# A change to a kernel

A Trainium2 kernel in Tile for eight cores. Each change is traced through the code before it is run; then its result is given, and at the end why.

## The inputs

From the reference program:

~~~python
D_MODEL = 1024
BATCH = 1
SEQ = 256
DEPTH = 1
DEC_BATCH = 1
DEC_SEQ = 2048
PAST_LEN = 256
GRID_W = 64
CONV_DIM = 512
CONV_WIDTH = 31
N_HEADS = 8
QK_NOPE = 64
QK_ROPE = 32
V_DIM = 64
Q_LORA = 256
KV_LORA = 128
N_EXPERTS = 16
EXPERT_FF = 512
EC_FACTOR = 2
ROPE_BASE = 10000.0
Q_BLOCK = 128
EPS = 1e-6
IN_SIZES = (2 * CONV_DIM, Q_LORA, KV_LORA, QK_ROPE, 2 * D_MODEL)
IN_COLS = sum(IN_SIZES)
IN_SPLITS = tuple(int(s) for s in np.cumsum(IN_SIZES)[:-1])
kernel_name = 'hybrid_conformer_mla_ec_moe_diffusion_step'
~~~

The reference program's inputs, by name, type and shape, before any split over the cores:

~~~text
x_prompt: bfloat16 [1, 256, 1024]
x_sample: bfloat16 [1, 2048, 1024]
cache_ckv: bfloat16 [1, 1, 256, 128]
cache_kpe: bfloat16 [1, 1, 256, 32]
c: bfloat16 [1, 1024]
c_ctx: bfloat16 [1024]
w_ada: bfloat16 [1, 1024, 6144]
b_ada: bfloat16 [1, 6144]
norm1: bfloat16 [1, 1024]
w_in: bfloat16 [1, 1024, 3488]
conv_dw: bfloat16 [1, 31, 512]
conv_dw_b: bfloat16 [1, 512]
conv_ln_g: bfloat16 [1, 512]
conv_ln_b: bfloat16 [1, 512]
w_conv_out: bfloat16 [1, 512, 1024]
q_norm: bfloat16 [1, 256]
w_qb: bfloat16 [1, 256, 768]
kv_norm: bfloat16 [1, 128]
w_kvb: bfloat16 [1, 128, 1024]
w_o_mla: bfloat16 [1, 512, 1024]
w_out: bfloat16 [1, 1024, 1024]
norm2: bfloat16 [1, 1024]
w_router: bfloat16 [1, 1024, 16]
w_e_gate: bfloat16 [1, 16, 1024, 512]
w_e_up: bfloat16 [1, 16, 1024, 512]
w_e_down: bfloat16 [1, 16, 512, 1024]
final_norm: bfloat16 [1024]
~~~

## The kernel

This version passes the check below. Parts that the changes do not touch are left out, as marked.

~~~python
import numpy as np
import ml_dtypes
import concourse.bass as bass
from concourse.libnrt import PhysicalAddress
from concourse.replica_groups import get_dma_mask_from_physical, logical_to_physical_core_id
from concourse import mybir
F32 = mybir.dt.float32
F32R = mybir.dt.float32r
F16 = mybir.dt.float16
BF16 = mybir.dt.bfloat16
I32 = mybir.dt.int32
U32 = mybir.dt.uint32
AF = mybir.ActivationFunctionType
OP = mybir.AluOpType
AX = mybir.AxisListType
ALL = ("core_a", "core_b", "hbm")
GROUPS = [list(range(8))]
EPS = 1e-6
def input_shard_spec():
    return {
        "w_ada": (None, None, ALL),
        "b_ada": (None, ALL),
        "w_qb": (None, None, ALL),
        "w_kvb": (None, None, ALL),
        "w_e_gate": (None, ALL, None, None),
        "w_e_up": (None, ALL, None, None),
        "w_e_down": (None, ALL, None, None),
    }
def _tables():
    n, half = 2048, 16
    rows = n // 64
    r = np.repeat(np.arange(rows), 64).astype(np.float32)
    c = np.tile(np.arange(64), rows).astype(np.float32)
    fr = (10000.0 ** (-np.arange(0, half, 2, dtype=np.float32) / half)).astype(np.float32)
    ar, ac = r[:, None] * fr, c[:, None] * fr
    cos = np.concatenate([np.cos(ar), np.cos(ar), np.cos(ac), np.cos(ac)], 1).astype(np.float32)
    sin = np.concatenate([-np.sin(ar), np.sin(ar), -np.sin(ac), np.sin(ac)], 1).astype(np.float32)
    tok = np.concatenate([cos, sin], 1)
    return tok, np.ascontiguousarray(tok.T)
def kernel(tc, ins, outs, dbg=None):
    nc = tc.nc
    P = 128
# ... lines 43 to 67 left out
    NR = 4
# ... lines 69 to 72 left out
    caps = np.tile(np.array([256.0, 32.0], np.float32), (128, 1))
# ... lines 74 to 88 left out
    with es:
        const = es.enter_context(tc.tile_pool(name="const", bufs=1))
        dram = es.enter_context(tc.tile_pool(name="dram", bufs=1, space=bass.MemoryType.DRAM))
        ps = es.enter_context(tc.tile_pool(name="ps", bufs=4, space=bass.MemoryType.PSUM))
        wk = es.enter_context(tc.tile_pool(name="wk", bufs=2))
        arena = es.enter_context(tc.tile_pool(name="arena", bufs=1))
        def A(shape, dt, off, name):
            return arena.tile(shape, dt, name=name, offset=off)
        R2, R3, R4, R5, R6, R7, R8, R9, R10 = 55808, 88064, 103936, 112128, 122304, 135456, 144672, 149792, 157984
        def mmt(shape=None, dt=F32):
            return ps.tile(shape or [P, 512], dt, tag="mm", bufs=4, name="mmt")
        def dump(name, ap, eng=None):
            if dbg is not None and name in dbg:
                (eng or nc.sync).dma_start(dbg[name], ap)
        V, S, G, T = nc.vector, nc.scalar, nc.gpsimd, nc.tensor
        id32 = const.tile([P, P], F32, name="id32")
        id16 = const.tile([P, P], F16, name="id16")
        idbf = const.tile([P, P], BF16, name="idbf")
        vrows = const.tile([64, P], BF16, name="vrows")
# ... lines 108 to 123 left out
        dwr = const.tile([31, 512], BF16, name="dwr")
# ... lines 125 to 138 left out
        qkg = const.tile([P, 384], BF16, name="qkg")
        nc.sync.dma_start(qkg[:, 0:256], ins["q_norm"][0:1, :].broadcast_to([P, 256]))
        nc.sync.dma_start(qkg[:, 256:384], ins["kv_norm"][0:1, :].broadcast_to([P, 128]))
        rtok = const.tile([P, 3, 64], F32, name="rtok")
# ... lines 143 to 145 left out
        mask = const.tile([P, 2], F32, name="mask")
        nc.sync.dma_start(mask[:], c_msk[bass.ds(pid, 1), :, :].rearrange("o p t -> (o p) t"))
        wkv = const.tile([P, 128], BF16, name="wkv")
        nc.sync.dma_start(wkv[:], ins["w_kvb"][0])
        wqr = const.tile([P, 2, 96], BF16, name="wqr")
        nc.sync.dma_start(wqr[:], ins["w_qb"][0].rearrange("(k p) c -> p k c", p=P))
        cck = const.tile([P, 2, 128], BF16, name="cck")
        nc.sync.dma_start(cck[:], ins["cache_ckv"][0, 0].rearrange("(a p) f -> p a f", p=P))
        ckp = const.tile([P, 2, 32], BF16, name="ckp")
# ... lines 155 to 165 left out
        partS = dram.tile([2048, 1024], BF16, name="partS")
        partP = dram.tile([256, 1024], BF16, name="partP")
        zt = const.tile([P, 512], BF16, name="zt")
# ... lines 169 to 171 left out
        onesh = const.tile([P, P], F16, name="onesh")
        V.memset(onesh[:], 1.0 / 512)
        onesb = const.tile([P, P], BF16, name="onesb")
        V.memset(onesb[:], 1.0 / 512)
        epst = const.tile([P, 1], F32, name="epst")
        V.memset(epst[:], EPS)
        negh = const.tile([P, 4], F32, name="negh")
# ... lines 179 to 181 left out
        vc = const.tile([P, 64], F32, name="vc")
        V.tensor_copy(vc[:], pv[:, 0:64])
        sg = wk.tile([P, 16], F32, name="sg")
        S.activation(sg[:], vc[:, 0:16], AF.Tanh, scale=0.5)
        sl = wk.tile([P, 16], F32, name="sl")
        V.scalar_tensor_tensor(sl[:], sg[:], 1.0, vc[:, 0:16], OP.add, OP.mult)
        V.tensor_scalar(sl[:], sl[:], 0.5, None, OP.mult)
        st = const.tile([P, 8, 4], F16, name="st")
# ... lines 190 to 196 left out
        mtmp = wk.tile([P, 6, 4], F32, name="mtmp")
        V.tensor_copy(mtmp[:].rearrange("p a b -> p (a b)"), pm[:, 0:24])
        mloc = const.tile([P, 6, 2], F32, name="mloc")
        V.tensor_tensor(mloc[:], mtmp[:, :, 0:2], mtmp[:, :, 2:4], OP.add)
        V.tensor_tensor(mloc[:], mloc[:], vc[:, 24:30].unsqueeze(2).to_broadcast([P, 6, 2]), OP.add)
        mall = const.tile([P, 8, 12], F32, name="mall")
# ... lines 203 to 206 left out
        ss = const.tile([P, 4], F32, name="ss")
        V.memset(ss[:], 1.0)
        rs = const.tile([P, 4], F32, name="rs")
        xT = A([P, 8, 348], F32, R2 + 18432, "xT")
        xs = [None] * 3
        for t in (1, 0, 2):
            n = 128 if t < 2 else 92
            junk = wk.tile([P, 1024], BF16, name="junk", bufs=1)
# ... lines 215 to 221 left out
        for k in range(8):
            px = mmt()
            for t in range(3):
                n = 128 if t < 2 else 92
                T.transpose(px[:, t * 128:t * 128 + n], xs[t][0:n, k * 128:(k + 1) * 128], id32[0:n, 0:n])
            (S.copy if k % 2 else V.tensor_copy)(xT[:, k, :], px[:, 0:348])
        mv = mall[:].rearrange("p r (j w) -> p (r j) w", w=2)
        a1 = const.tile([P, 8, 2], F32, name="a1")
# ... lines 230 to 233 left out
        for k in range(8):
            htmp = wk.tile([P, 288], F32, name="htmp")
# ... lines 236 to 244 left out
        TT = ((0, 32), (32, 128), (160, 128))
        kvout = const.tile([32, 160], BF16, name="kvout")
        qs = const.tile([P, 6], F32, name="qs")
        V.memset(qs[:], 1.0)
        qr = const.tile([P, 6], F32, name="qr")
        pqs = [ps.tile([P, 512], F32, tag=tg, bufs=2, name="pq") for tg in ("o", "o", "st")]
# ... lines 251 to 254 left out
        for t, (o, n) in enumerate(TT):
# ... lines 256 to 260 left out
            junk = wk.tile([P, 1024], BF16, name="junk", bufs=1)
# ... lines 262 to 264 left out
        for t, (o, n) in enumerate(TT):
# ... lines 266 to 274 left out
            ksw = wk.tile([P, 32], F32, name="ksw")
# ... lines 276 to 289 left out
            pt3 = pt[:, 0:384].rearrange("p (b c) -> p b c", b=3)[:, :, 0:n]
            S.copy(snd[:, 0:3, o:o + n], pt3)
            S.copy(snd[64:96, 6, o:o + n], pt[0:32, 384:384 + n])
            V.tensor_tensor(snd[:, 3:6, o:o + n], pt3, snd[:, 0:3, o:o + n], OP.subtract)
            V.tensor_tensor(snd[96:128, 6, o:o + n], pt[0:32, 384:384 + n], snd[64:96, 6, o:o + n], OP.subtract)
        gat = A([P, 8, 7, 288], F16, R2, "gat")
        kvd = dram.tile([32, 8, 160], BF16, name="kvd")
# ... lines 297 to 305 left out
        dwT = const.tile([P, 4, 32], BF16, name="dwT")
        V.tensor_scalar(dwT[:, :, 0:31], pdw[:, 0:128].rearrange("p (a b) -> p a b", a=4)[:, :, 0:31], 0.5, None, OP.mult)
        hgb = const.tile([P, 8], F32, name="hgb")
# ... lines 309 to 311 left out
        dgp = dgx.enter_context(tc.tile_pool(name="dgp", bufs=1))
        dwF = wk.tile([P, 32], F32, name="dwF", bufs=1)
        V.tensor_copy(dwF[:, 0:31], dwT[:, 3, 0:31])
        for ch in range(3):
            if ch < 2:
                dg = A([P, 31, 128], BF16, (R3, R3 + 7936)[ch], f"diag{ch}")
            else:
                dg = dgp.tile([P, 31, 128], BF16, name="diag2")
# ... lines 320 to 324 left out
        for ch in (3, 0, 1, 2):
# ... lines 326 to 328 left out
            sgb = wk.tile([P, 348], F32, name="sgb", bufs=1)
# ... lines 330 to 336 left out
        def conv_dve():
            V.tensor_scalar(acc[:], vt[:, 3, 0:318], dwF[:, 0:1], vc[:, 33:34], OP.mult, OP.add)
            for tap in range(1, 30):
                V.scalar_tensor_tensor(acc[:], vt[:, 3, tap:tap + 318], dwF[:, tap:tap + 1], acc[:], OP.mult, OP.add)
            for (a, n, d) in ((0, 32, 0), (62, 256, 32)):
                V.scalar_tensor_tensor(cv[:, 3, d:d + n], vt[:, 3, 30 + a:30 + a + n], dwF[:, 30:31], acc[:, a:a + n], OP.mult, OP.add)
            G.tensor_copy(cvh[:, 3, :], cv[:, 3, :])
        def conv_taps():
            for ch in range(3):
                pc = ps.tile([P, 512], F32, tag="o", bufs=2, name="pc")
                for tap in range(31):
                    T.matmul(pc[:, 0:318], diags[ch][:, tap, :], vt[:, ch, tap:tap + 318], start=(tap == 0), stop=(tap == 30))
                    if tap % 4 == 3:
                        yield
                S.activation(cv[:, ch, 0:32], pc[:, 0:32], AF.Identity, bias=vc[:, 30 + ch:31 + ch])
                S.activation(cv[:, ch, 32:288], pc[:, 62:318], AF.Identity, bias=vc[:, 30 + ch:31 + ch])
                V.tensor_copy(cvh[:, ch, :], cv[:, ch, :])
                yield
# ... lines 355 to 378 left out
        mrow = const.tile([P, 2, 48], F32, name="mrow")
        V.tensor_copy(mrow[:], mv.rearrange("p g w -> p w g"))
        t2 = wk.tile([P, 2, 8], F32, name="t2")
# ... lines 382 to 387 left out
        mr = const.tile([96, P], F32, name="mr")
        V.tensor_copy(mr[:], pr[0:96, 0:128])
        mr16 = const.tile([96, P], F16, name="mr16")
        V.tensor_copy(mr16[:], pr[0:96, 0:128])
        mdram = dram.tile([2, 48, P], F32, name="mdram")
        nc.sync.dma_start(mdram[:].rearrange("w g p -> (w g) p"), mr[:])
        mdram16 = dram.tile([2, 48, P], F16, name="mdram16")
        nc.sync.dma_start(mdram16[:].rearrange("w g p -> (w g) p"), mr16[:])
        wq = const.tile([P, 2, 128], BF16, name="wq")
        V.tensor_copy(wq[:, :, 0:96], wqr[:])
        for b in range(4):
            V.tensor_copy(wq[:, :, 96 + b * 8:104 + b * 8], wqr[:, :, 64 + (b ^ 1) * 8:72 + (b ^ 1) * 8])
        KA = A([97, 2560], F32R, 0, "KA")
        QA = A([97, 2304], F32R, 10240, "QA")
        ckT = A([P, 256], BF16, 19456, "ckT")
        ckP = A([P, 2, 8, 32], F16, 19968, "ckP")
        VA = A([P, 20, 128], F16, R8, "VA")
        V.tensor_copy(KA[96:97, :], onesh[96:97, 0:1].to_broadcast([1, 2560]))
        V.tensor_scalar(KA[96:97, :], KA[96:97, :], 512.0, None, OP.mult)
        G.memset(VA[:, :, 64:128], 1.0)
        id32r = const.tile([P, P], F32R, name="id32r")
        V.tensor_copy(id32r[:], id32[:])
        one1 = const.tile([P, 1], F32, name="one1")
        V.memset(one1[:], 1.0)
        pck = mmt([P, 1024], BF16)
        for a in range(2):
            T.transpose(pck[:, a * 128:(a + 1) * 128], cck[:, a, :], idbf[:])
            T.transpose(pck[0:32, 256 + a * 128:384 + a * 128], ckp[:, a, :], idbf[:])
        V.tensor_copy(ckT[:], pck[:, 0:256])
        S.copy(KA[64:96, 0:256], pck[0:32, 256:512])
        pk = mmt()
        T.matmul(pk[0:64, 0:256], wkv[:, 0:64], ckT[:], start=True, stop=True)
        S.copy(KA[0:64, 0:256], pk[0:64, 0:256])
        for h in range(2):
            G.tensor_copy(ckP[:, h, :, :], gat[:, :, 2 + 3 * h, 0:32])
        def cpr(h, a=0, n=256):
            return ckP[:, h, :, :].rearrange("p a b -> p (a b)")[:, a:a + n]
        QS = QA[:, 0:2048].rearrange("p (b r t) -> p r b t", b=4, r=8)
        selk = const.tile([P, 32], F16, name="selk")
        for h in range(2):
            G.tensor_copy(selk[64 + 32 * h:96 + 32 * h, :], id16[64 + 32 * h:96 + 32 * h, 64 + 32 * h:96 + 32 * h])
        def build_k(m):
            pk = mmt()
            if m < 4:
                n, c0 = 512, 256 + 512 * m
                srcs = [gat[:, 2 * m:2 * m + 2, 2 + 3 * h, 32:288] for h in range(2)]
                pe_ = gat[64:128, 2 * m:2 * m + 2, 6, 32:288]
            else:
                n, c0 = 256, 2304
                srcs = [cpr(h) for h in range(2)]
                pe_ = gat[64:128, :, 6, 0:32]
            for h in range(2):
                T.matmul(pk[0:64, 0:n], wkv[:, 0:64], srcs[h], start=(h == 0), stop=(h == 1))
            T.matmul(pk[64:96, 0:n], selk[64:128, :], pe_, start=True, stop=True)
            S.copy(KA[0:96, c0:c0 + n], pk[0:96, 0:n])
        def build_q(m):
            pq = mmt()
            n = 512 if m < 4 else 256
            i = 0
            for h in range(2):
                for kc in range(2):
                    rhs = gat[:, 2 * m:2 * m + 2, 3 * h + kc, 32:288] if m < 4 else gat[:, :, 3 * h + kc, 0:32]
                    T.matmul(pq[:, 0:n], wq[:, kc, :], rhs, start=(i == 0), stop=(i == 3))
                    i += 1
            if m < 4:
                for r in range(2):
                    S.copy(QS[0:64, 2 * m + r, :, :], pq[0:64, r * 256:r * 256 + 256].rearrange("p (b t) -> p b t", b=4))
                qm = wk.tile([P, 512], F32, name="qm", bufs=1)
                V.tensor_tensor(qm[64:128, :], pq[64:128, :], rfeat[64:128, m * 512:m * 512 + 512], OP.mult)
                for r in range(2):
                    qm4 = qm[:, r * 256:r * 256 + 256].rearrange("p (b t) -> p b t", b=4)
                    V.tensor_tensor(QS[64:96, 2 * m + r, :, :], qm4[64:96], qm4[96:128], OP.add)
            else:
                S.copy(QA[0:96, 2048:2304], pq[0:96, 0:256])
        def build_v(g):
            pvv = mmt()
            cnt = 8 if g < 2 else 4
            for i in range(cnt):
                ch = g * 8 + i
                if ch < 2:
                    lhs = ckT[:, ch * 128:(ch + 1) * 128]
                elif ch < 18:
                    r, hf = (ch - 2) // 2, (ch - 2) % 2
                    lhs = gat[:, r, 2, 32 + hf * 128:160 + hf * 128]
                else:
                    lhs = cpr(0, (ch - 18) * 128, 128)
                T.matmul(pvv[:, i * 64:(i + 1) * 64], lhs, wkv[:, 64:128], start=True, stop=True)
            (V.tensor_copy if g else S.copy)(VA[:, g * 8:g * 8 + cnt, 0:64], pvv[:, 0:cnt * 64].rearrange("p (a b) -> p a b", a=cnt))
        cg = A([P, 8, 288], F16, R7, "cg")
        ga = A([P, 8, 288], F16, R7 + 4608, "ga")
        def gate(j):
            pg = mmt()
            for k in range(8):
                T.matmul(pg[:, 0:288], winG[:, k, j * 128:128 + j * 128], hh[:, k, 30:318], start=(k == 0), stop=(k == 7))
            S.activation((cg if j < 8 else ga)[:, j % 8, :], pg[:, 0:288], AF.Tanh, scale=0.5)
        def wco_unit(j):
            pg = mmt()
            for k in range(4):
                T.matmul(pg[:, 0:288], wco[:, k, j * 128:(j + 1) * 128], cs[:, k, :], start=(k == 0), stop=(k == 3))
            V.scalar_tensor_tensor(cg[:, j, :], cg[:, j, :], 1.0, pg[:, 0:288], OP.add, OP.mult)
        def kvq():
            for m in range(4):
                build_k(m)
                yield
                build_q(m)
                yield
            build_k(4)
            yield
            build_q(4)
            yield
            for m in range(3):
                build_v(m)
                yield
        def gates():
            for j in range(16):
                gate(j)
                yield
        def wcos():
            for j in range(8):
                wco_unit(j)
                yield
        def chain(*gens):
            for g in gens:
                yield from g
        def merge(*streams):
            live = [[g, n, 0] for g, n in streams]
            while live:
                st_ = min(live, key=lambda z: z[2] / z[1])
                try:
                    next(st_[0])
                    st_[2] += 1
                except StopIteration:
                    live.remove(st_)
        def take(g, n):
            for _ in range(n):
                try:
                    next(g)
                except StopIteration:
                    return
                yield
        def view(t_, a, t):
            o, n = TT[t]
            return t_[:, a * o:a * o + a * n].rearrange("p (a f) -> p a f", a=a)
        def pass1(b):
            tiles = range(16, 18) if b == 4 else range(4 * b, 4 * b + 4)
            keysets = [(2304, 256)] if b == 4 else [(i * 512, 512 if i < 4 else 256) for i in range(5)]
            for z in tiles:
                mx = wk.tile([P, 5], F32, name="mx", bufs=3)
                for i, (k0, n) in enumerate(keysets):
                    p1 = mmt()
                    T.matmul(p1[:, 0:n], QA[0:96, z * 128:z * 128 + 128], KA[0:96, k0:k0 + n], start=True, stop=True)
                    V.tensor_reduce(mx[:, i:i + 1], p1[:, 0:n], AX.X, OP.max)
                    yield
                V.tensor_reduce(Z[:, z, 96:97], mx[:, 0:len(keysets)], AX.X, OP.max, negate=True)
            n = 128 * len(tiles)
            pz = mmt()
            for i, z in enumerate(tiles):
                T.matmul(pz[0:97, i * 128:(i + 1) * 128], Z[:, z, :], id16[:], start=True, stop=True)
            S.copy(QA[96:97, b * 512:b * 512 + n], pz[96:97, 0:n])
            yield
        def pass2(b, odst):
            chunks = range(18, 20) if b == 4 else range(18)
            n = 256 if b == 4 else 512
            po = ps.tile([P, 512], F32, tag="o", bufs=2, name="po")
            pend = []
            def pv(last):
                ch, pe, first = pend.pop(0)
                T.matmul(po[:, 0:n], VA[:, ch, :], pe[:, 0:n], start=first, stop=last)
            for i, ch in enumerate(chunks):
                pS = ps.tile([P, 512], F32, tag="st", bufs=2, name="pS")
                T.matmul(pS[:, 0:n], KA[:, ch * 128:(ch + 1) * 128], QA[:, b * 512:b * 512 + n], start=True, stop=True)
                pe = wk.tile([P, 512], F16, name="pe", bufs=4)
                S.activation(pe[:, 0:n], pS[:, 0:n], AF.Exp)
                pend.append((ch, pe, i == 0))
                if len(pend) > 1:
                    pv(False)
                yield
            pv(True)
            yield
            epi.append(epilogue(b, n, po, odst))
        def epilogue(b, n, po, odst):
            nq = n // 128
            srow = wk.tile([65, 512], F32, name="srow", bufs=1)
            S.copy(srow[64:65, 0:n], po[64:65, 0:n])
            yield
            pr_ = mmt()
            for i in range(nq):
                T.matmul(pr_[:, i:i + 1], srow[64:65, i * 128:(i + 1) * 128], one1[64:65, 0:1], start=True, stop=True)
            rc4 = wk.tile([P, 4], F32, name="rc4")
            V.reciprocal(rc4[:, 0:nq], pr_[:, 0:nq])
            rrep = wk.tile([P, 4, 64], F32R, name="rrep", bufs=1)
            V.tensor_copy(rrep[:, 0:nq, :], rc4[:, 0:nq].unsqueeze(2).to_broadcast([P, nq, 64]))
            yield
            pb_ = mmt()
            for i in range(nq):
                T.matmul(pb_[0:64, i * 128:(i + 1) * 128], rrep[:, i, :], id32r[:], start=True, stop=True)
            rc = wk.tile([64, 512], F32, name="rc", bufs=1)
            S.copy(rc[:, 0:n], pb_[0:64, 0:n])
            V.tensor_tensor(odst, po[0:64, 0:n].rearrange("p (a b) -> p a b", a=8), rc[:, 0:n].rearrange("p (a b) -> p a b", a=8), OP.mult)
            yield
        def exchange_o(t):
            src, dst = view(osb, 8, t), view(oal, 8, t)
            with tc.collective(replica_groups=GROUPS, shared_outs=[dst], sems=1) as cc:
                (s0,) = cc.sems
                inc = cc.remote_dma_broadcast_einops(dst, src, remote_sem=s0, rearrange="R p S f -> S p R f")
                cc.wait_inc(s0, inc, acquire=[dst])
        def tail(t):
            o, n = TT[t]
            w = 1 if t == 0 else 0
            o8, o4 = view(oal, 8, t), view(oap, 4, t)
            o8 = o8.rearrange("p (k two) f -> p two k f", two=2)
            V.tensor_copy(o4[0:64], o8[:, 0])
            V.tensor_copy(o4[64:128], o8[:, 1])
            for g in range(2):
                pa = mmt()
                for j in range(4):
                    for k in range(4):
                        T.matmul(pa[:, j * 128:j * 128 + n], wo[:, k, (4 * g + j) * 128:(4 * g + j + 1) * 128], o4[:, k, :], start=(k == 0), stop=(k == 3))
                aog = wk.tile([P, 4, 128], F32, name="aog", bufs=1)
                p3 = pa[:].rearrange("p (b c) -> p b c", b=4)[:, :, 0:n]
                V.scalar_tensor_tensor(aog[:, :, 0:n], ga[:, 4 * g:4 * g + 4, o:o + n], 1.0, p3, OP.add, OP.mult)
                V.tensor_tensor(mix[:, 4 * g:4 * g + 4, o:o + n], aog[:, :, 0:n], cg[:, 4 * g:4 * g + 4, o:o + n], OP.add)
                yield
            yield
            junk = wk.tile([P, 1024], BF16, name="junk", bufs=1)
            for hf in range(2):
                po = mmt()
                for k in range(8):
                    T.matmul(po[0:n, :], mix[:, k, o:o + n], wout[:, k, hf * 512:(hf + 1) * 512], start=(k == 0), stop=(k == 7))
                c = slice(hf * 512, (hf + 1) * 512)
                V.tensor_tensor(x2[0:n, t, c], po[0:n, :], rowv["g1", w][0:n, c], OP.mult)
                V.tensor_tensor(x2[0:n, t, c], x2[0:n, t, c], xm[0:n, t, c], OP.add)
                S.activation(junk[0:n, c], x2[0:n, t, c], AF.Square, accum_out=s2[0:n, 2 * t + hf:2 * t + hf + 1])
                yield
            V.tensor_tensor(r2[0:n, t:t + 1], s2[0:n, 2 * t:2 * t + 1], s2[0:n, 2 * t + 1:2 * t + 2], OP.add)
            G.tensor_scalar(r2[0:n, t:t + 1], r2[0:n, t:t + 1], 1.0 / 1024, EPS, OP.mult, OP.add)
            G.tensor_tensor(r2[0:n, t:t + 1], r2[0:n, t:t + 1], negh[0:n, 0:1], OP.pow)
            x2T = A([P, 8, 128], F32, 47616 + 4096, f"x2T{t}")
            for g in (0, 1):
                ph = mmt()
                for b in range(4):
                    T.transpose(ph[:, b * 128:b * 128 + n], x2[0:n, t, (g * 4 + b) * 128:(g * 4 + b + 1) * 128], id32[0:n, 0:n])
                p3 = ph[:].rearrange("p (b c) -> p b c", b=4)[:, :, 0:n]
                S.copy(x2T[:, g * 4:g * 4 + 4, 0:n], p3)
                yield
            pl = mmt()
            for k in range(8):
                T.matmul(pl[0:n, 0:16], x2T[:, k, 0:n], wrA[:, w, k, :], start=(k == 0), stop=(k == 7))
            yield
            lg = wk.tile([P, 16], F32, name="lg")
            V.scalar_tensor_tensor(lg[0:n, :], pl[0:n, 0:16], r2[0:n, t:t + 1], cstT[0:n, w * 16:w * 16 + 16], OP.mult, OP.add)
            yield
            nm = wk.tile([P, 2], F32, name="nm")
            V.tensor_reduce(nm[0:n, 0:1], lg[0:n, :], AX.X, OP.max, negate=True)
            ex = wk.tile([P, 16], F32, name="ex")
            S.activation(ex[0:n, :], lg[0:n, :], AF.Exp, bias=nm[0:n, 0:1], accum_out=nm[0:n, 1:2])
            V.reciprocal(nm[0:n, 1:2], nm[0:n, 1:2])
            V.tensor_scalar(ex[0:n, :], ex[0:n, :], nm[0:n, 1:2], None, OP.mult)
            ex3 = wk.tile([P, 16, 3], BF16, name="ex3")
            for i in range(3):
                V.tensor_copy(ex3[0:n, :, i], ex[0:n, :])
                if i < 2:
                    V.tensor_tensor(ex[0:n, :], ex[0:n, :], ex3[0:n, :, i], OP.subtract)
            if t == 2:
                pt = mmt([P, 1024], BF16)
                T.transpose(pt[0:48, 0:n], ex3[0:n, :, :].rearrange("p a b -> p (a b)"), idbf[0:n, 0:n])
                V.tensor_copy(affT[:, o:o + n], pt[0:48, 0:n])
            h2 = A([P, 1024], F32, 47616, f"h2_{t}")
            h2b = wk.tile([P, 1024], BF16, name="h2b", tag="b2k")
            for hf in range(2):
                c = slice(hf * 512, (hf + 1) * 512)
                V.scalar_tensor_tensor(h2[0:n, c], x2[0:n, t, c], r2[0:n, t:t + 1], rowv["A2", w][0:n, c], OP.mult, OP.mult)
                V.tensor_tensor(h2b[0:n, c], h2[0:n, c], rowv["B2", w][0:n, c], OP.add)
            nc.sync.dma_start(h2d_in[t][:, :], h2b[0:n, :])
            yield
            yield
            if t < 2:
                pt = mmt([P, 1024], BF16)
                T.transpose(pt[0:48, 0:n], ex3[0:n, :, :].rearrange("p a b -> p (a b)"), idbf[0:n, 0:n])
                V.tensor_copy(affT[:, o:o + n], pt[0:48, 0:n])
            yield
        def keep_warm(n):
            pw = mmt()
            for _ in range(n):
                T.matmul(pw[:], id16[:], rowv["g2", 0][:, 0:512], start=True, stop=True)
        def gather_h2(t):
            n = TT[t][1]
            dst = h2dP[:]
            with tc.collective(replica_groups=GROUPS, shared_outs=[dst], sems=1) as cc:
                (s0,) = cc.sems
                inc = cc.remote_dma_broadcast_einops(dst, h2d_in[t][:, :], remote_sem=s0, repeat="R t d -> S (R t) d")
                cc.wait_inc(s0, inc, acquire=[dst])
        def ov(t, b):
            return view(osb, 8, t) if t == 0 else view(osb, 8, t)[:, :, (b % 2) * 64:(b % 2) * 64 + 64]
        def run(g):
            for _ in g:
                pass
        def rest(t):
            yield from tail(t)
            if t == 0:
                gather_h2(t)
            yield
        conv_dve()
        taps = conv_taps()
        for _ in range(16):
            next(taps)
        gts = gates()
        merge((taps, 9), (kvq(), 13), (take(gts, 4), 4))
        dgx.close()
        lp = es.enter_context(tc.tile_pool(name="lp", bufs=1))
        wo = A([P, 4, 1024], BF16, R2, "wo")
        nc.sync.dma_start(wo[:], ins["w_o_mla"][0].rearrange("(k p) c -> p k c", p=P))
        wout = A([P, 8, 1024], BF16, R2 + 8192, "wout")
        nc.sync.dma_start(wout[:], ins["w_out"][0].rearrange("(k p) c -> p k c", p=P))
        xm = A([P, 3, 1024], BF16, R2 + 24576, "xm")
        nc.sync.dma_start(xm[0:32, 0, :], x_p[0, bass.ds(pid * 32, 32), :])
        nc.sync.dma_start(xm[:, 1:3, :], x_s[0, bass.ds(pid * 256, 256), :].rearrange("(a p) f -> p a f", p=P))
        wr = lp.tile([P, 8, 16], BF16, name="wr")
        nc.sync.dma_start(wr[:], ins["w_router"][0].rearrange("(k p) c -> p k c", p=P))
        wr32 = lp.tile([P, 8, 16], F32, name="wr32")
        G.tensor_copy(wr32[:], wr[:])
        wrA = lp.tile([P, 2, 8, 16], F32, name="wrA")
        pcs = mmt()
        for w in range(2):
            G.tensor_tensor(wrA[:, w, :, :], wr32[:], mrow[:, w, 32:40].unsqueeze(2).to_broadcast([P, 8, 16]), OP.mult)
            for k in range(8):
                T.matmul(pcs[0:1, w * 16:w * 16 + 16], mrow[:, w, 24 + k:25 + k], wr32[:, k, :], start=(k == 0), stop=(k == 7))
        crow = lp.tile([1, 160], F32, name="crow")
        V.memset(crow[:, 32:160], 1.0)
        V.tensor_copy(crow[:, 0:32], pcs[0:1, 0:32])
        pcs2 = mmt()
        T.matmul(pcs2[:, 0:32], crow[:, 32:160], crow[:, 0:32], start=True, stop=True)
        cstT = lp.tile([P, 32], F32, name="cstT")
        V.tensor_copy(cstT[:], pcs2[:, 0:32])
        rowv = {}
        for (nm, g0, dt, off) in (("g1", 16, F16, R3 + 8192), ("A2", 32, F32, R9), ("B2", 24, F32, R3), ("g2", 40, F16, R9 + 8192)):
            for w in range(2):
                sz = 4096 if dt == F32 else 2048
                rt_ = A([P, 1024], dt, off + w * sz, f"{nm}{w}")
                rowv[nm, w] = rt_
                src = (mdram if dt == F32 else mdram16)[w:w + 1, g0:g0 + 8, :].rearrange("w g p -> w (g p)")
                nc.sync.dma_start(rt_[:], src.broadcast_to([P, 1024]))
        triT = lp.tile([P, 384], BF16, name="triT")
        nc.sync.dma_start(triT[:], c_tri[:, :])
        selT = lp.tile([P, 256], F32, name="selT")
        nc.sync.dma_start(selT[:], c_sel[:, :])
        bselT = lp.tile([6, 130], BF16, name="bselT")
        nc.sync.dma_start(bselT[:], c_bsel[:, :])
        pstT = lp.tile([P, NR], I32, name="pstT")
        nc.sync.dma_start(pstT[:], c_pst[:, :])
        capT = lp.tile([P, 2], F32, name="capT")
        nc.sync.dma_start(capT[:], c_caps[:, :])
        payT = lp.tile([P, 18, 2, 4], F16, name="payT")
        payS = lp.tile([P, 18, 2], F16, name="payS")
        nc.sync.dma_start(payS[:].rearrange("p a b -> p (a b)"), c_pay[:, :])
        for e in range(2):
            G.tensor_copy(payT[:, :, e, 0:2], payS[:])
        iot = lp.tile([P, 256], F16, name="iot")
        G.iota(iot[:], [[1, 256]], base=0, channel_multiplier=0, allow_small_or_imprecise_dtypes=True)
        Z = A([P, 18, 97], F16, R3 + 12288, "Z")
        G.memset(Z[:], 0.0)
        p1s = chain(pass1(4), pass1(0), pass1(1), pass1(2), pass1(3))
        merge((conv_norm(), 6), (take(gts, 6), 6), (take(p1s, 10), 10))
        merge((chain(gts, wcos()), 14), (take(p1s, 26), 26))
        we = []
        def load_w(e, which):
            off = ((23040, 31232, 39424), (47616, 0, 8192))[e][which]
            nm = ("w_e_gate", "w_e_up", "w_e_down")[which]
            t_ = A([P, 8, 512] if which < 2 else [P, 4, 1024], BF16, off, f"we{e}{which}")
            if e == 1:
                G.tensor_copy(t_[0:6, 0, 0:1], af[:, 0, 0:1])
            nc.sync.dma_start(t_[:], ins[nm][0, e].rearrange("(k p) c -> p k c", p=P))
            return t_
        we.append([load_w(0, i) for i in range(3)])
        fnb = A([P, 1024], BF16, R4 + 28672, "fnb")
        nc.sync.dma_start(fnb[:], ins["final_norm"][:].unsqueeze(0).broadcast_to([P, 1024]))
        osb = A([64, 8 * 288], F16, R4 + 12288, "osb")
        oal = A([64, 8 * 288], F16, R4 + 16896, "oal")
        oap = A([P, 4 * 288], F16, R4 + 21504, "oap")
        mix = A([P, 8, 288], F16, R4 + 23808, "mix")
        x2 = A([P, 3, 1024], F32, R4, "x2")
        s2 = lp.tile([P, 6], F32, name="s2")
        V.memset(s2[:], 1.0)
        r2 = lp.tile([P, 4], F32, name="r2")
        h2d_in = [dram.tile([n, 1024], BF16, name=f"h2d_in{t}") for t, (o, n) in enumerate(TT)]
        h2dS = dram.tile([2048, 1024], BF16, name="h2dS")
        h2dP = dram.tile([256, 1024], BF16, name="h2dP")
        affT = lp.tile([48, 288], BF16, name="affT")
        epi = []
        def flush():
            yield
            while epi:
                yield from epi.pop(0)
        def ex_o(t):
            yield from flush()
            exchange_o(t)
            yield
        merge((pass2(4, ov(0, 4)), 3))
        merge((pass2(0, ov(1, 0)), 19), (take(p1s, 25), 25), (ex_o(0), 10))
        merge((pass2(1, ov(1, 1)), 19), (take(p1s, 99), 26), (flush(), 5))
        merge((pass2(2, ov(2, 2)), 19), (chain(ex_o(1), rest(0)), 25))
        t1 = rest(1)
        merge((pass2(3, ov(2, 3)), 19), (chain(flush(), take(t1, 9)), 20))
        run(flush())
        keep_warm(7)
        exchange_o(2)
        run(t1)
        run(tail(2))
        nc.sync.dma_start(outs[2][0, 0].rearrange("(r t) f -> t r f", r=8), kvd[:, :, 0:128])
        nc.sync.dma_start(outs[3][0, 0].rearrange("(r t) f -> t r f", r=8), kvd[:, :, 128:160])
        dump("x2", x2[:])
        af = A([6, 8, 288], BF16, R7 + 4608, "af")
        with tc.collective(replica_groups=GROUPS, shared_outs=[af[:], h2dS[0:1024, :], h2dS[1024:2048, :]], sems=3) as cc:
            i0 = cc.remote_dma_broadcast_einops(af[:], affT[:], remote_sem=cc.sems[0], rearrange="R (S a) f -> S a R f")
            cc.wait_inc(cc.sems[0], i0, acquire=[af[:]])
            for t in (1, 2):
                dst = h2dS[(t - 1) * 1024:t * 1024, :]
                i1 = cc.remote_dma_broadcast_einops(dst, h2d_in[t][:, :], remote_sem=cc.sems[t], repeat="R t d -> S (R t) d")
                cc.wait_inc(cc.sems[t], i1, acquire=[dst])
        ye = [None] * 3
        ye[0] = A([P, 8, 256], BF16, 16384, "ye0")
        x2c0 = A([P, 256], F32, 20480, "x2c0")
        fnb0 = A([P, 256], BF16, 22528, "fnb0")
        for c4 in range(4):
            cs4, cp4 = slice(c4 * 256, (c4 + 1) * 256), slice(c4 * 32, (c4 + 1) * 32)
            nc.sync.dma_start(x2c0[cp4, :], x2[0:32, 0, cs4])
            nc.sync.dma_start(fnb0[cp4, :], fnb[0:32, cs4])
        rep4 = A([P, P], F32, R3 + 12800, "rep4")
        nc.sync.dma_start(rep4[:], c_rep4[:, :])
        we.append([load_w(1, i) for i in range(3)])
        afb = A([P, 8, 288], F32, R2, "afb")
        afh = A([P, 8, 288], BF16, R7, "afh")
        x2r = [None] + [[A([P, 512], F32R, R4 + 18432 + (t - 1) * 4096 + hf * 2048, f"x2r{t}{hf}") for hf in range(2)] for t in (1, 2)]
        x2r0 = A([P, 256], F32R, 21504, "x2r0")
        S.copy(x2r0[:], x2c0[:])
        for r in range(8):
            pb = mmt()
            T.matmul(pb[:, 0:288], bselT[:, 0:128], af[:, r, :], start=True, stop=True)
            V.tensor_copy(afh[:, r, :], pb[:, 0:288].bitcast(BF16).rearrange("p (f two) -> p f two", two=2)[:, :, 1])
            S.copy(afb[:, r, :], pb[:, 0:288])
        for t in (1, 2):
            n = TT[t][1]
            for hf in range(2):
                S.copy(x2r[t][hf][0:n, :], x2[0:n, t, hf * 512:(hf + 1) * 512])
        pk = mmt()
        afp = lp.tile([6, 256], BF16, name="afp")
        G.tensor_copy(afp[:].rearrange("p (r t) -> p r t", r=8), af[:, :, 0:32])
        for ch in range(18):
            if ch < 16:
                src = af[:, ch // 2, 32 + (ch % 2) * 128:160 + (ch % 2) * 128]
            else:
                src = afp[:, (ch - 16) * 128:(ch - 15) * 128]
            T.matmul(pk[:, ch * 2:ch * 2 + 2], src, bselT[:, 128:130], start=True, stop=True)
        afk = lp.tile([P, 18, 2], F32, name="afk")
        V.tensor_copy(afk[:].rearrange("p a b -> p (a b)"), pk[:, 0:36])
        lo = lp.tile([P, 2], I32, name="lo")
        V.memset(lo[:], 0)
        cj = A([P, 8, 256], BF16, R2 + 25600, "cj")
        cjp = wk.tile([P, 8, 32], BF16, name="cjp", bufs=1)
        for i in range(NR):
            th = wk.tile([P, 2], I32, name="th")
            V.tensor_tensor(th[:], lo[:], pstT[:, i:i + 1].to_broadcast([P, 2]), OP.add)
            thf = th[:].bitcast(F32)
            cnt = wk.tile([P, 2], F32, name="cnt")
            src = afh if i < 2 else afb
            G.tensor_scalar(cjp[:], src[:, :, 0:32], thf[:, 1:2], None, OP.is_ge)
            V.tensor_scalar(cj[:], src[:, :, 32:288], thf[:, 0:1], None, OP.is_ge, OP.add, accum_out=cnt[:, 0:1])
            V.tensor_reduce(cnt[:, 1:2], cjp[:].rearrange("p a b -> p (a b)"), AX.X, OP.add)
            se = wk.tile([P, 2], BF16, name="se")
            V.tensor_tensor(se[:], cnt[:], capT[:], OP.is_ge)
            pn = mmt()
            T.matmul(pn[:, 0:2], triT[:, 256:384], se[:], start=True, stop=True)
            dl = wk.tile([P, 2], I32, name="dl")
            V.tensor_scalar(dl[:], pn[:, 0:2], float(1 << (24 - 6 * i)), None, OP.mult)
            V.tensor_tensor(lo[:], lo[:], dl[:], OP.add)
        pth = mmt()
        for e in range(2):
            T.matmul(pth[:, e * 2:e * 2 + 2], selT[:, e * 128:(e + 1) * 128], lo[:].bitcast(F32), start=True, stop=True)
        thr = lp.tile([P, 2, 2], F32, name="thr")
        V.tensor_copy(thr[:].rearrange("p a b -> p (a b)"), pth[:, 0:4])
        mk = lp.tile([P, 18, 2], BF16, name="mk")
        V.tensor_tensor(mk[:, 0:16, :], afk[:, 0:16, :], thr[:, :, 0].unsqueeze(1).to_broadcast([P, 16, 2]), OP.is_ge)
        V.tensor_tensor(mk[:, 16:18, :], afk[:, 16:18, :], thr[:, :, 1].unsqueeze(1).to_broadcast([P, 2, 2]), OP.is_ge)
        exc = lp.tile([P, 18, 2], BF16, name="exc")
        V.memset(exc[:], 0.0)
        ca = wk.tile([P, 16, 2], F32, name="ca")
        V.tensor_copy(ca[:], mk[:, 0:16, :])
        for sft in (1, 2, 4, 8):
            cb = wk.tile([P, 16, 2], F32, name="cb")
            V.tensor_copy(cb[:, 0:sft, :], ca[:, 0:sft, :])
            V.tensor_tensor(cb[:, sft:16, :], ca[:, sft:16, :], ca[:, 0:16 - sft, :], OP.add)
            ca = cb
        V.tensor_copy(exc[:, 1:16, :], ca[:, 0:15, :])
        V.tensor_copy(exc[:, 17, :], mk[:, 16, :])
        pp = mmt()
        T.matmul(pp[:, 0:36], triT[:, 0:128], mk[:].rearrange("p a b -> p (a b)"), start=True, stop=False)
        T.matmul(pp[:, 0:36], triT[:, 128:256], exc[:].rearrange("p a b -> p (a b)"), start=False, stop=True)
        pos = lp.tile([P, 18, 2], F32, name="pos")
        pf = pos[:].rearrange("p a b -> p (a b)")
        V.tensor_scalar(pf, pp[:, 0:36], 1.0, None, OP.add)
        V.tensor_tensor(pos[:], pos[:], mk[:], OP.mult)
        V.tensor_scalar(pf, pf, -1.0, None, OP.add)
        V.tensor_copy(payT[:, :, :, 2], afk[:])
        V.tensor_tensor(payT[:, :, :, 3], afk[:], payT[:, :, :, 2], OP.subtract)
        ix = lp.tile([P, 6, 4], F32, name="ix")
        V.memset(ix[:], 0.0)
        idx = lp.tile([P, 6], I32, name="idx")
        val = lp.tile([P, 6], F32, name="val")
        for e in range(2):
            pidx = mmt()
            oh = A([P, 16, 256], F16, R2 + 9216 + e * 8192, f"oh{e}")
            ohp = lp.tile([P, 2, 32], F16, name="ohp", tag=f"ohp{e}")
            for ch in range(16):
                V.tensor_scalar(oh[:, ch, :], iot[:], pos[:, ch, e:e + 1], None, OP.is_equal)
            for ch in range(2):
                V.tensor_scalar(ohp[:, ch, :], iot[:, 0:32], pos[:, 16 + ch, e:e + 1], None, OP.is_equal)
            for hf in range(2):
                for ch in range(16):
                    T.matmul(pidx[:, hf * 4:hf * 4 + 4], oh[:, ch, hf * 128:(hf + 1) * 128], payT[:, ch, e, :], start=(ch == 0), stop=(ch == 15))
            for ch in range(2):
                T.matmul(pidx[0:32, 8:12], ohp[:, ch, :], payT[:, 16 + ch, e, :], start=(ch == 0), stop=(ch == 1))
            V.tensor_copy(ix[:, 3 * e:3 * e + 2, :].rearrange("p a b -> p (a b)"), pidx[:, 0:8])
            V.tensor_copy(ix[0:32, 3 * e + 2, :], pidx[0:32, 8:12])
            c = slice(3 * e, 3 * e + 3)
            V.scalar_tensor_tensor(idx[:, c], ix[:, c, 0], 64.0, ix[:, c, 1], OP.mult, OP.add)
            V.tensor_tensor(val[:, c], ix[:, c, 2], ix[:, c, 3], OP.add)
        keep_warm(0)
        for e in range(2):
            wg_, wu_, wd_ = we[e]
            xgT = A([P, 8, 288], BF16, R7 + e * 4608, f"xgT{e}")
            groups = [(3 * e + 2, 32, 256), (3 * e, 128, 0), (3 * e + 1, 128, 128)]
            for (g, n, c0) in groups:
                xg = A([P, 1024], BF16, R4 + 12288 + (g % 3) * 2048, f"xg{g}")
                nc.gpsimd.indirect_dma_start(out=xg[0:n, :], out_offset=None, in_=(h2dP if n == 32 else h2dS)[:], in_offset=bass.IndirectOffsetOnAxis(ap=idx[0:n, g:g + 1].bitcast(U32), axis=0))
                for hb in range(2):
                    px = mmt([P, 1024], BF16)
                    for b in range(4):
                        T.transpose(px[:, b * 128:b * 128 + n], xg[0:n, (hb * 4 + b) * 128:(hb * 4 + b + 1) * 128], idbf[0:n, 0:n])
                    p3 = px[:, 0:512].rearrange("p (b c) -> p b c", b=4)[:, :, 0:n]
                    (V.tensor_copy if hb else S.copy)(xgT[:, hb * 4:hb * 4 + 4, c0:c0 + n], p3)
            ac = A([P, 4, 288], BF16, R8 + e * 2304, f"ac{e}")
            for j in range(4):
# ... lines 930 to 935 left out
                sl_ = wk.tile([P, 288], F32, name="sl_")
# ... lines 937 to 949 left out
        sqd = lp.tile([1, 1], F32, name="sqd")
        S.activation(sqd[:], ac[0:1, 3, 0:1], AF.Square)
        S.activation(sqd[:], sqd[:], AF.Sqrt, bias=epst[0:1, 0:1])
        keep_warm(16)
        s3 = lp.tile([P, 6], F32, name="s3")
        recv = [A([P, 8, 1024] if t else [P, 8, 256], BF16, (39424, R2 + 16384, 0)[t], f"recv{t}") for t in range(3)]
        shared = [recv[t][:] for t in range(3)] + [ye[t][:] for t in range(3)]
        with tc.collective(replica_groups=GROUPS, shared_outs=shared, sems=9) as cc:
# ... lines 958 to 965 left out
            for t in range(3):
                W = 512 if t else 256
                tm = A([P, 1024] if t else [P, 256], F32, (R3 + 13312, R9, R9 + 4096)[t], f"tm{t}")
                yo = ye[t][:, 0, :]
                junk = wk.tile([P, 1024], BF16, name="junk", bufs=1)
# ... lines 971 to 981 left out
                rr = wk.tile([P, 1], F32, name="rr")
# ... lines 983 to 995 left out
                if t == 0:
                    keep_warm(12)
                if t == 0:
                    continue
                s_near, s_far = cc.sems[2 + 2 * t], cc.sems[3 + 2 * t]
                for arm in tc.SwitchCoreId([mybir.EngineType.Pool], n=128):
                    me = arm.logical % 8
                    root = arm.logical - me
                    def phys(r):
                        return logical_to_physical_core_id(root + r, arm.node_id_4)
                    def incs(a, b):
                        return bin(get_dma_mask_from_physical(phys(a), phys(b))).count("1")
                    def send(tt, slot, to, sem):
                        pa = PhysicalAddress.from_phys(phys(to), node_id=arm.node_id_4)
                        src = ye[tt][:, 0, :] if slot == me else ye[tt][:, slot, :]
                        cc.remote_dma(ye[tt][:, slot, :], src, remote_sem=sem, pid=pa.pnc, routing_id=pa.rid, dma_engine_mask=get_dma_mask_from_physical(int(arm) % 128, phys(to)))
# ... lines 1012 to 1040 left out
~~~

## The check

Each version is built for the chip and then run in the instruction-level simulator with its race detector on. The run must end, and the outputs must be finite and agree with the reference within bounds. A version can fail by a data race, a semaphore race, a deadlock, NaN or inf, wrong values, a read of memory that it has not written, or a refusal by the build. The simulator fills memory that was never written with NaN and refuses most reads of bytes that still belong to an earlier tile. Tile gives a tile its slot at its first write; tiles of one tag take their slots in the order in which the code first writes them, while other ready work may be reordered; a deadlock over slots is found when the kernel is built.

## Change 1, to the kernel above

~~~diff
--- before.py
+++ after.py
@@ -581,9 +581,7 @@
             pb_ = mmt()
             for i in range(nq):
                 T.matmul(pb_[0:64, i * 128:(i + 1) * 128], rrep[:, i, :], id32r[:], start=True, stop=True)
-            rc = wk.tile([64, 512], F32, name="rc", bufs=1)
-            S.copy(rc[:, 0:n], pb_[0:64, 0:n])
-            V.tensor_tensor(odst, po[0:64, 0:n].rearrange("p (a b) -> p a b", a=8), rc[:, 0:n].rearrange("p (a b) -> p a b", a=8), OP.mult)
+            V.tensor_tensor(odst, po[0:64, 0:n].rearrange("p (a b) -> p a b", a=8), pb_[0:64, 0:n].rearrange("p (a b) -> p a b", a=8), OP.mult)
             yield
         def exchange_o(t):
             src, dst = view(osb, 8, t), view(oal, 8, t)
@@ -628,7 +626,7 @@
                 for b in range(4):
                     T.transpose(ph[:, b * 128:b * 128 + n], x2[0:n, t, (g * 4 + b) * 128:(g * 4 + b + 1) * 128], id32[0:n, 0:n])
                 p3 = ph[:].rearrange("p (b c) -> p b c", b=4)[:, :, 0:n]
-                S.copy(x2T[:, g * 4:g * 4 + 4, 0:n], p3)
+                (S.copy if g else V.tensor_copy)(x2T[:, g * 4:g * 4 + 4, 0:n], p3)
                 yield
             pl = mmt()
             for k in range(8):
@@ -789,7 +787,7 @@
         t1 = rest(1)
         merge((pass2(3, ov(2, 3)), 19), (chain(flush(), take(t1, 9)), 20))
         run(flush())
-        keep_warm(7)
+        keep_warm(0)
         exchange_o(2)
         run(t1)
         run(tail(2))
~~~

### Trace

1. The hunks, in order.
 - Epilogue: `rc` (SBUF, pool `wk`, bufs=1) and its `S.copy` go. `V.tensor_tensor(odst, ...)` now takes `po[0:64, 0:n]` (PSUM tag "o") and `pb_[0:64, 0:n]` (PSUM tag "mm").
 - `tail`: the copy of `ph` (PSUM "mm") into `x2T` moves to Vector for g=0 and stays on Scalar for g=1.
 - Driver: `keep_warm(7)` becomes `keep_warm(0)`, before `exchange_o(2)`.

2. Shapes in the epilogue. For b=4, n=256 and nq=2; `rearrange("p (a b) -> p a b", a=8)` gives [64, 8, 32], and `ov(0, 4)` is `view(osb, 8, 0)`, also [64, 8, 32]. For b=0, 1, 2 and 3, n=512 and nq=4, so both inputs are [64, 8, 64] and `odst` is a 64-wide half of a 128-wide view. All start at partition 0. The shapes agree.

3. Are the bytes of `pb_` written before the read? The loop `T.matmul(pb_[0:64, i * 128:(i + 1) * 128], rrep[:, i, :], id32r[:], start=True, stop=True)` covers columns 0 to 255 for nq=2 and 0 to 511 for nq=4. The multiply reads columns 0:n of those same 64 partitions. `po` was written over [:, 0:n] by the `pv` matmuls. Every byte read has a writer under its own name.

4. Do the removed lines take an ordering with them? `S.copy(rc...)` waited on the matmuls into `pb_`, and the multiply waited on that copy. The multiply now reads `pb_` directly, so Tile derives the wait on TensorE itself. `po` and `pb_` are live tiles of different tags and hence different banks; another engine's access to either is tracked as well. No race appears here.

5. Do the slots hold? `pb_` keeps its "mm" slot until the multiply instead of until the Scalar copy. The multiply needs only `po` and `pb_`, both complete by then, and the writes into `odst`. Nothing it waits for needs a new "mm" slot first, so four "mm" slots suffice as before. `po` was already held to this same multiply, so its two "o" slots are unaffected. Dropping `rc` only frees SBUF.

6. Are the new operands legal for VectorE? `po` comes from `ps.tile([P, 512], F32, tag="o", ...)` and `pb_` from `mmt()`, that is `ps.tile(..., tag="mm", ...)`; the pool is `space=bass.MemoryType.PSUM`. Both are tensor inputs of one `tensor_tensor`, and neither is a pointer scalar. The Trainium skill's PSUM page states that a VectorE instruction may take at most one tensor input from PSUM; given two, the chip reads the second as zeros and reports no error. The exceptions it lists are pointer scalars and the two MATCH_VALUE_LOAD pairs, and neither covers this instruction. Here the second input is `pb_`, the reciprocal factors, so the rule is broken on every epilogue, b=4 first.

7. Does other code show two PSUM inputs to be tolerated? `V.tensor_tensor(snd[:, 3:6, o:o + n], pt3, snd[:, 0:3, o:o + n], OP.subtract)` first copies PSUM to `snd` and reads that. `wco_unit` reads `cg` and `pg`, one PSUM tensor. In `lg`, `pl` is the only PSUM input. The removed `rc` copy was what brought one factor into SBUF. No printed instruction reads two PSUM tensors.

8. What would follow if the instruction were let through with the chip's behaviour? Each `odst` would be `po` times 0, so `osb` would be zero and the attention output lost: finite but wrong. If the builder applies the operand rule, the kernel is refused first.

9. `tail`: `(S.copy if g else V.tensor_copy)` sends g=0 to Vector with one PSUM input, F32 to SBUF F32, [128, 4, n]. Each g writes its own half, `g * 4:g * 4 + 4`, and the router matmuls read all eight afterwards under tracked dependencies. This is legal. The r2 operations before it on GpSimd touch other bytes.

10. `keep_warm(0)`: `pw = mmt()` is made, the loop runs zero times and `pw` is never written, so it takes no slot. A `keep_warm(0)` before the expert loop already does the same. The dropped matmuls had no reader.

11. Weighing. Waits, slots, shapes and the other two hunks hold. The epilogue multiply breaks an operand rule on every schedule, and it does so when the instruction is created, before anything runs. The likeliest first failure is therefore a refusal by the build. Zeros giving wrong values come second, and a pass needs both builder and simulator to ignore the rule.

Verdict before the run: the build refuses it (chance of passing: 21 in 100).

### Result

The version was refused by the build.

~~~text
AssertionError: tensor_tensor: in0 and in1 cannot both be in PSUM; an instruction reads at most one non-scalar input from PSUM (copy one to SBUF first)
~~~

## Trying a fix

Step 6 of the trace found this fault. In the message, in0 is `po[0:64, 0:n]` of tag "o" and in1 is `pb_[0:64, 0:n]` of tag "mm", both from the PSUM pool. One factor has to reach SBUF first, which the removed `rc` copy supplied.

~~~diff
--- before.py
+++ after.py
@@ -582,5 +582,7 @@
             for i in range(nq):
                 T.matmul(pb_[0:64, i * 128:(i + 1) * 128], rrep[:, i, :], id32r[:], start=True, stop=True)
-            V.tensor_tensor(odst, po[0:64, 0:n].rearrange("p (a b) -> p a b", a=8), pb_[0:64, 0:n].rearrange("p (a b) -> p a b", a=8), OP.mult)
+            rc = wk.tile([64, 512], F32, name="rc", bufs=1)
+            S.copy(rc[:, 0:n], pb_[0:64, 0:n])
+            V.tensor_tensor(odst, po[0:64, 0:n].rearrange("p (a b) -> p a b", a=8), rc[:, 0:n].rearrange("p (a b) -> p a b", a=8), OP.mult)
             yield
         def exchange_o(t):
~~~

The multiply again has one PSUM input, `po`, and one SBUF input, `rc`, so the assertion has nothing to refuse. The space in `wk` and the "mm" and "o" slots return to those of the passing kernel. The risk left is in the two kept hunks: the Vector copy of `ph` for g=0 reads one PSUM tensor and writes its own half of `x2T`, and `keep_warm(0)` leaves `pw` unwritten, as the existing call does. Chance of passing: 95 in 100.

The patched version passed the check.

The run confirms that the build accepts the patched version and that it passes the whole check; it was not run on a chip. The patch cures the fault, since `pb_` now reaches the multiply through SBUF. It gives up the epilogue hunk, the direct read of `pb_`. Copying `po[0:64, 0:n]` to SBUF instead would also leave one PSUM input. The Vector copy in `tail` and `keep_warm(0)` passed together; neither was tested alone.

## Why change 1 failed

The deciding rule is that a Vector instruction takes at most one tensor input from PSUM. The Trainium skill's PSUM page states it, and the builder asserts it for `tensor_tensor`. Before the change, the Scalar copy into `rc` protected the multiply by bringing one factor into SBUF. The build refuses the changed version, so no program exists and nothing reaches a chip.

The trace in hindsight. The forecast before the first run was right, and for the real cause; step 6 decided it.

The refusal settles the question that step 8 left open: the builder applies the operand rule itself. The refused version ran nothing, so it did not test steps 9 and 10, on the Vector copy in `tail` and on `keep_warm(0)`. The patched version keeps both and passed, which agrees with those steps. It restores `rc`, so the ordering and slots of the direct read, steps 4 and 5, stay untested.

To carry over. When a copy out of PSUM is removed so that a Vector instruction reads the bank directly, look up the pool of its other tensor input; two tensor inputs from PSUM are refused.
